# A change to a kernel

A Trainium2 kernel in Tile. Each change is traced through the code before it is run; then its result is given, and at the end why.

## The inputs

From the reference program:

~~~python
D_MODEL = 1024
BATCH = 1
SEQ = 256
DEPTH = 1
GRID_W = 64
CTX_LEN = 256
N_HEADS_M = 4
HEAD_DIM_M = 128
W_M = N_HEADS_M * HEAD_DIM_M
N_HEADS_H = 4
HEAD_DIM_H = 128
W_H = N_HEADS_H * HEAD_DIM_H
CONV_K = 3
CHUNK_M = 64
CHUNK_H = 32
N_EXPERTS = 32
TOP_K = 4
D_EXPERT = D_MODEL
SWIGLU_LIMIT = 7.0
SWIGLU_ALPHA = 1.702
MOE_BLOCK = 256
EPS = 1e-6
SPLIT_SIZES = (2 * W_M, W_M, W_M, W_H, W_H, W_H, 2 * W_H, D_MODEL, D_MODEL, 4 * N_HEADS_M)
SPLIT_POINTS = tuple(np.cumsum(SPLIT_SIZES)[:-1].tolist())
N_IN = int(sum(SPLIT_SIZES))
kernel_name = 'hybrid_mlstm_hgrn2_moe_dit'
_drawn_inputs = setup_inputs
def setup_inputs(seed: int = 0) -> dict:
    key = jax.random.key(seed)
    ks = jax.random.split(key, 32)
    nrm = jax.random.normal
    D, F, E, H = D_MODEL, D_EXPERT, N_EXPERTS, N_HEADS_M
    i_bias = 0.1 * nrm(ks[10], (DEPTH, 2, H))
    f_bias = 3.0 + 3.0 * jax.random.uniform(ks[11], (DEPTH, 2, H))
    b_in = jnp.concatenate([0.02 * nrm(ks[12], (DEPTH, N_IN - 4 * H)),
                            jnp.concatenate([i_bias, f_bias], axis=1).reshape(DEPTH, 4 * H)], axis=-1)
    return {
        'x': nrm(ks[0], (BATCH, SEQ, D)),
        'c': nrm(ks[1], (BATCH, D)),
        'ctx': nrm(ks[2], (BATCH, CTX_LEN, D)),
        'c_ctx': nrm(ks[3], (D,)),
        'w_ada': 0.5 * D ** -0.5 * nrm(ks[4], (DEPTH, D, 6 * D)),
        'b_ada': 0.02 * nrm(ks[5], (DEPTH, 6 * D)),
        'norm_mix_pre': 1.0 + 0.05 * nrm(ks[6], (DEPTH, D)),
        'norm_mix_post': 1.0 + 0.05 * nrm(ks[7], (DEPTH, D)),
        'norm_ffn_pre': 1.0 + 0.05 * nrm(ks[8], (DEPTH, D)),
        'norm_ffn_post': 1.0 + 0.05 * nrm(ks[9], (DEPTH, D)),
        'w_in': D ** -0.5 * nrm(ks[13], (DEPTH, D, N_IN)),
        'b_in': b_in,
        'conv_w': (CONV_K * CONV_K) ** -0.5 * nrm(ks[14], (DEPTH, CONV_K, CONV_K, 2 * W_M)),
        'lb_raw': 0.1 * nrm(ks[15], (DEPTH + 1, 2, W_H)),
        'm_norm': 1.0 + 0.05 * nrm(ks[16], (DEPTH, W_M)),
        'h_norm': 1.0 + 0.05 * nrm(ks[17], (DEPTH, W_H)),
        'w_pa': W_M ** -0.5 * nrm(ks[18], (DEPTH, W_M, D)),
        'w_pb': W_H ** -0.5 * nrm(ks[19], (DEPTH, W_H, D)),
        'w_out': D ** -0.5 * nrm(ks[20], (DEPTH, D, D)),
        'w_router': D ** -0.5 * nrm(ks[21], (DEPTH, D, E)),
        'b_router': 0.01 * nrm(ks[22], (DEPTH, E)),
        'w_gu': D ** -0.5 * nrm(ks[23], (DEPTH, E, D, 2 * F)),
        'b_gu': 0.02 * nrm(ks[24], (DEPTH, E, 2 * F)),
        'w_dn': F ** -0.5 * nrm(ks[25], (DEPTH, E, F, D)),
        'b_dn': 0.02 * nrm(ks[26], (DEPTH, E, D)),
    }
def setup_inputs(seed=0):
    import zlib
    import numpy as np
    out = dict(_drawn_inputs(seed))
    spreads = {}
    factors = {'norm_ffn_post': 3.786, 'lb_raw': 8.0, 'b_router': 4.083, 'b_gu': 8.0, 'b_dn': 8.0}
    for name, (base, spread) in spreads.items():
        noise = np.random.default_rng([zlib.crc32(name.encode()), seed]).standard_normal(out[name].shape)
        drawn = base * np.exp(spread * noise) if base else spread * noise
        out[name] = __import__('jax').numpy.asarray(drawn.astype(out[name].dtype))
    for name, factor in factors.items():
        out[name] = (out[name] * factor).astype(out[name].dtype)
    return out
~~~

## The kernel

This version passes the check below. Parts that the changes do not touch are left out, as marked.

~~~python
from contextlib import ExitStack
import concourse.bass as bass
import concourse.tile as tile
from concourse import mybir
from concourse._compat import with_exitstack
F32 = mybir.dt.float32
F32R = mybir.dt.float32r
BF = mybir.dt.bfloat16
I32 = mybir.dt.int32
U32 = mybir.dt.uint32
AF = mybir.ActivationFunctionType
OP = mybir.AluOpType
AX = mybir.AxisListType
PSUM = bass.MemoryType.PSUM
P = 128
D = 1024
KB = 8
T = 256
NTOK = 512
HM = 4
E = 32
CAP = 64
EPS = 1e-6
BIG = 30000.0
NEG = -1e30
LEVELS = (64, 32, 16, 8, 4, 2, 1)
NTERM = 11
MQ, MK, MV, MO = 0, 512, 1024, 1536
HQ, HI, HG, HF = 2048, 2560, 3072, 3584
GA, GB, MG = 4608, 5632, 6656
C_ID, C_TRI, C_IOT, C_ROW, C_CM = 0, 128, 256, 320, 352
C_LM = C_CM + 256
NCONST = C_LM + NTERM * 32
# ... lines 34 to 44 left out
        same = s // (2 * b) == t // (2 * b)
# ... lines 46 to 54 left out
def layer_kernel(ctx: ExitStack, tc, x, c, ctxt, c_ctx, w_ada, b_ada, n_mix_pre, n_mix_post, n_ffn_pre,
# ... lines 56 to 61 left out
    w_gu, b_gu, w_dn, b_dn = w_gu[0], b_gu[0], w_dn[0], b_dn[0]
    def show(name, ap):
        if dbg is not None and name in dbg:
            nc.gpsimd.dma_start(dbg[name], ap)
    def pool(name, space=None, stack=ctx):
        kw = {} if space is None else {"space": space}
        return stack.enter_context(tc.tile_pool(name=name, bufs=1, reuse_waits="tile", **kw))
    def bcast_rows(vec, n):
        return bass.AP(tensor=vec.tensor, offset=vec.offset, ap=[[0, P], [1, n]])
    cp = pool("cp")
    keep = pool("keep")
    ident = cp.tile([P, P], F32, name="ident")
    tri = cp.tile([P, P], BF, name="tri")
    onb = cp.tile([P, P], BF, name="onb")
    idb = cp.tile([P, P], BF, name="idb")
    iot = cp.tile([P, CAP], F32, name="iot")
    ecol = cp.tile([P, E], F32, name="ecol")
    wr_sb = cp.tile([P, KB, E], F32, name="wr_sb")
    br_sb = cp.tile([P, E], F32, name="br_sb")
    eps = cp.tile([P, 1], F32, name="eps")
    yss = cp.tile([P, 16], F32, name="yss")
    nc.vector.memset(eps, EPS)
    nc.vector.memset(onb, 1.0)
    B_ADA, N_PRE, CV, CCTX, B_IN = 0, 48, 56, 64, 72
    CONV, LB, MN, HN = 0, 72, 88, 92
    g2n = keep.tile([P, D], F32, name="g2n")
    xr = keep.tile([P, 4 * D], F32, name="xr")
    x1, h2 = (xr[:, i * 2 * D:(i + 1) * 2 * D].rearrange("p (c d) -> p c d", c=2) for i in range(2))
    hmh = keep.tile([P, 4 * 512], F32, name="hmh")
# ... lines 91 to 96 left out
    qT = fp.tile([P, HM, T], F32, name="qT")
    kT = fp.tile([P, HM, NTOK], F32, name="kT")
    img = [fp.tile([P, 6, 66], F32, name=f"img{i}") for i in range(2)]
    cim = fp.tile([P, 258], F32, name="cim")
    xh = fp.tile([P, KB, NTOK], F32R, name="xh")
    xl = fp.tile([P, KB, NTOK], F32R, name="xl")
    msk = fp.tile([P, NCONST - C_CM], F32, name="msk")
    cmask = msk[:, 0:256].rearrange("p (d t) -> p d t", d=2)
    lmask = msk[:, 256:].rearrange("p (n t) -> p n t", t=32)
    cols = fp.tile([P, 124], F32, name="cols")
    cols2 = fp.tile([P, 96], F32, name="cols2")
    mgb = fp.tile([P, 2], F32, name="mgb")
    wmg = fp.tile([P, KB, 16], F32, name="wmg")
    bvi = fp.tile([P, 2, 512], F32, name="bvi")
    shc = fp.tile([P, 2, KB], F32, name="shc")
    scc = fp.tile([P, 2, KB], F32, name="scc")
    lb = fp.tile([P, 8], F32, name="lb")
    olb = fp.tile([P, 8], F32, name="olb")
    nb = fp.tile([P, 8], F32, name="nb")
    ss = fp.tile([P, 4], F32, name="ss")
    cs = fp.tile([P, KB, 32], F32, name="cs")
    csig = fp.tile([P, 16], F32, name="csig")
    ada_sb = fp.tile([P, 2, 512], F32, name="ada_sb")
    ringr, ringh, ringl = [front.enter_context(tc.tile_pool(name=n, bufs=b, side="right", reuse_waits="tile"))
                           for n, b in (("ringr", 2), ("ringh", 2), ("ringl", 2))]
    def raw_tile():
        return ringr.tile([P, 2048], F32, name="w", tag="w")
    st = ExitStack()
    sp = pool("sp", stack=st)
    rows = sp.tile([P, P], F32, name="rows")
    rows2 = sp.tile([P, P], F32, name="rows2")
    x_sb = x1
    mrow = sp.tile([P, 512], F32, name="mrow")
    ada_w = [sp.tile([P, 2048], F32, name=f"aw{k}") for k in range(KB)]
# ... lines 131 to 147 left out
    nc.gpsimd.memset(cim, 0.0)
    def ada_load(c0, k):
        w = raw_tile()
        nc.sync.dma_start(w, w_ada[k * P:(k + 1) * P, c0:c0 + 2048])
        return w
    def ada_mm(bank, w, k):
        for j in range(4):
            nc.tensor.matmul(bank[32 * j:32 * j + 32, :], cs[:, k, :], w[:, 512 * j:512 * j + 512],
                             start=(k == 0), stop=(k == KB - 1), skip_group_check=True)
    def mm_bank():
        return psm.tile([P, 512], F32, name="mm", tag="mm", bufs=3)
    def half(w_, k0, nk, c0, n):
        def load():
            w = raw_tile()
            nc.sync.dma_start(w.rearrange("p (k f) -> p k f", f=n),
                              w_[k0 * P:(k0 + nk) * P, c0:c0 + n].rearrange("(k p) f -> p k f", p=P))
            return w
        return load
    def split(w, eng):
        hi = ringh.tile([P, 2048], F32R, name="wh", tag="wh")
        nc.scalar.copy(hi, w)
        lo = ringl.tile([P, 2048], F32R, name="wl", tag="wl")
        eng.tensor_tensor(lo, w, hi.bitcast(F32), op=OP.subtract)
        return hi, lo
    def mm3(o, l_, r_, start, stop):
        nc.tensor.matmul(o, l_[0], r_[0], start=start, stop=False)
        nc.tensor.matmul(o, l_[0], r_[1], start=False, stop=False)
        nc.tensor.matmul(o, l_[1], r_[0], start=False, stop=stop)
    tcol = psm.tile([P, 124], F32, name="tcol", tag="tr", bufs=1)
# ... lines 177 to 181 left out
    tcol2 = psm.tile([P, 96], F32, name="tcol2", tag="O", bufs=1)
# ... lines 183 to 186 left out
    nc.scalar.activation(lb, lb, AF.Sigmoid)
    def rstd_of(dst, src, n):
        nc.scalar.activation(dst, src, AF.Ln, bias=eps, scale=1.0 / n)
        nc.scalar.activation(dst, dst, AF.Exp, scale=-0.5)
    def tokens_T(toks, r, junk):
# ... lines 192 to 195 left out
        for i in range(2):
            nc.vector.tensor_scalar(toks[:, i], toks[:, i], sl[:, i:i + 1], None, op0=OP.mult)
            for g in range(2):
                tp = psm.tile([P, 4, P], F32, name="tp", tag="A", bufs=2)
# ... lines 200 to 206 left out
    def modulate(r):
        for k in range(KB):
            sl = slice(r * T, (r + 1) * T)
            nc.vector.tensor_scalar(xh[:, k, sl], xs[:, k], scc[:, r, k:k + 1], shc[:, r, k:k + 1], op0=OP.mult,
                                    op1=OP.add)
            nc.scalar.activation(xs[:, k], xs[:, k], AF.Identity, scale=scc[:, r, k:k + 1], bias=shc[:, r, k:k + 1])
            nc.vector.tensor_sub(xl[:, k, sl], xs[:, k], xh[:, k, sl].bitcast(F32))
# ... lines 214 to 218 left out
    mt = psm.tile([P, 4, P], F32, name="mt", tag="tr", bufs=1)
# ... lines 220 to 231 left out
    def after(instructions):
        stack = ExitStack()
        for i_ in instructions:
            stack.enter_context(tc.issue_after(i_.ins))
        return stack
    def exp_table(instructions):
        with after(instructions):
            ld = nc.scalar.preload_act_table_set("natural_log_exp_and_others")
        return after([ld])
    def step(n=1):
        for _ in range(n):
            while work:
                try:
                    next(work[0])
                    break
                except StopIteration:
                    work.pop(0)
    def blocks_T(n, *evac):
        def run(hi, lo):
            h3, l3 = (a.rearrange("p (k f) -> p k f", k=KB) for a in (hi, lo))
            for j, ev in enumerate(evac):
                def blk(j=j, ev=ev):
                    b = mm_bank()
                    cs_ = slice(j * P, (j + 1) * P)
                    for k in range(KB):
                        mm3(b[:, 0:n], (h3[:, k, cs_], l3[:, k, cs_]), (xh[:, k, 0:n], xl[:, k, 0:n]), k == 0,
                            k == KB - 1)
                    ev(b)
                yield blk
        return run
    def blocks_N(ev):
        def run(hi, lo):
            h3, l3 = (a.rearrange("p (k f) -> p k f", k=KB) for a in (hi, lo))
            for i in range(2):
                def blk(i=i):
                    b = mm_bank()
                    for c2 in range(2):
                        ts_ = slice((2 * i + c2) * P, (2 * i + c2 + 1) * P)
                        for k in range(KB):
                            mm3(b[:, c2 * 256:(c2 + 1) * 256], (xh[:, k, ts_], xl[:, k, ts_]), (h3[:, k], l3[:, k]),
                                k == 0, k == KB - 1)
                    ev(b, i)
                yield blk
# ... lines 275 to 279 left out
    lf = hp.tile([P, 8, NTOK], F32, name="lf")
    kk = hp.tile([P, 8, NTOK], F32, name="kk")
    hq_ = hg2.enter_context(tc.tile_pool(name="hq_", bufs=1, side="right", reuse_waits="tile"))
    hqT = hq_.tile([P, HM, T], F32, name="hqT")
    hi_sb = hq_.tile([P, 4, 512], F32, name="hi_sb")
    scm = [hq_.tile([P, T], F32, name=f"scm{d}") for d in range(2)]
    cons1 = hq_.tile([P, T], F32, name="cons1")
# ... lines 287 to 291 left out
    pts = psm.tile([P, 4, P], F32, name="pts")
    nc.vector.memset(pts, 0.0)
    def ev_hq(j):
        def ev(b):
            sg = hq_.tile([P, T], F32, name="sg", tag="sg", bufs=2)
            sig.append(nc.scalar.activation(sg, b[:, 0:T], AF.Sigmoid, bias=bi(HQ + j * P)))
            nc.vector.scalar_tensor_tensor(hqT[:, j], b[:, 0:T], bi(HQ + j * P), sg, op0=OP.add, op1=OP.mult)
        return ev
    def ev_hf(r):
        def ev(b):
            sig.append(nc.scalar.activation(lf[:, r], b, AF.Sigmoid, bias=bi(HF + r * P)))
            sig.append(nc.scalar.activation(kk[:, r], b, AF.Sigmoid, bias=nb[:, r:r + 1], scale=-1.0))
        return ev
    def ev_hi(cc):
        def ev(b, i):
            nc.vector.tensor_add(hi_sb[:, 2 * i:2 * i + 2, cc * 256:(cc + 1) * 256], b.rearrange("p (c f) -> p c f", c=2),
                                 bvi[:, 1:2, cc * 256:(cc + 1) * 256].to_broadcast([P, 2, 256]))
        return ev
    def log_f(r):
        nc.scalar.activation(lf[:, r], lf[:, r], AF.Ln, scale=olb[:, r:r + 1], bias=lb[:, r:r + 1])
        nc.vector.tensor_scalar(kk[:, r], kk[:, r], olb[:, r:r + 1], None, op0=OP.mult)
    def hgrn_head(h):
        q = hqT[:, h]
        rl = (h, 4 + h)
        A = hq_.tile([P, 2, T], F32, name="A", tag="A_", bufs=1)
        nc.vector.tensor_tensor_scan(A[:, 0], scm[0], lf[:, rl[0], 0:T], 0.0, OP.mult, OP.add)
        nc.vector.tensor_tensor_scan(A[:, 1, ::-1], scm[1][:, ::-1], lf[:, rl[1], 0:T][:, ::-1], 0.0, OP.mult, OP.add)
        G = hq_.tile([P, 2, T], F32, name="G", tag="G_", bufs=1)
# ... lines 320 to 327 left out
        X = xr[:, 0:14 * T].rearrange("p (d l t) -> p d l t", d=2, t=T)
        Y = hq_.tile([P, 2, 4, P], F32, name="Y", tag="Y", bufs=1)
        q2 = q.rearrange("p (c t) -> p c t", c=2)
        ks = hq_.tile([P, T], F32, name="ks", tag="ks", bufs=1)
# ... lines 332 to 364 left out
        tr = psm.tile([P, 2, 2, P], F32, name="trh", tag="tr", bufs=1)
# ... lines 366 to 368 left out
        kt = hq_.tile([P, 2, 2, P], F32, name="kt", tag="kt", bufs=1)
# ... lines 370 to 372 left out
        so = psm.tile([P, 2, P], F32, name="so", tag="O", bufs=1)
# ... lines 374 to 376 left out
        s0 = hq_.tile([P, 2, P], F32, name="s0", tag="s0", bufs=1)
# ... lines 378 to 380 left out
        for ch in range(2):
# ... lines 382 to 391 left out
        pt = hq_.tile([P, 4, P], F32, name="pt", tag="pt", bufs=1)
        nc.scalar.activation(pt, pts, AF.Identity)
        for ch in range(2):
            db = psm.tile([P, NTERM, 32], F32, name="db", tag="A", bufs=2)
# ... lines 396 to 403 left out
            dm = hq_.tile([P, NTERM, 32], F32, name="dm", tag="dm", bufs=1)
            nc.vector.tensor_mul(dm, db, lmask)
            ds_ = hq_.tile([P, 32], F32, name="ds_", tag="ds_", bufs=2)
# ... lines 407 to 411 left out
        for ch in range(2):
            o = psm.tile([P, P], F32, name="ho_", tag="O", bufs=1)
# ... lines 414 to 443 left out
    M = {}
    def mlstm_pool():
        hg1.close()
        M["stack"] = ExitStack()
        mp = M["mp"] = pool("mp", stack=M["stack"])
        M["v"] = mp.tile([P, 4, HM, P + 1], F32, name="v_sb")
        nc.gpsimd.memset(M["v"][:, :, :, P:P + 1], 1.0)
        M["one"] = mp.tile([R36, NTOK], F32, name="cone")
        nc.gpsimd.memset(M["one"], 1.0)
        for n in ("gi", "gf", "ga", "gb"):
            M[n] = mp.tile([R36, NTOK], F32, name=n + "_")
        M["gcol"] = mp.tile([P, 8, R36], F32, name="gcol")
    def gates():
# ... lines 457 to 460 left out
        wz = mp.tile([P, KB, P], F32R, name="wz", tag="wt0")
        wzl = mp.tile([P, KB, P], F32R, name="wzl", tag="wt1")
# ... lines 463 to 473 left out
        for dst, base, col in ((gi, 0, 0), (gf, 64, 1)):
# ... lines 475 to 491 left out
        tg = psm.tile([P, 8, R36], F32, name="tg", tag="tr", bufs=1)
# ... lines 493 to 497 left out
    def silu_qk():
        sg = hq_.tile([P, 2, NTOK], F32, name="csg", tag="Y")
        n_ = 0
        for h in range(HM):
            for a, n, sc in ((qT[:, h], T, float(P) ** -0.5), (kT[:, h], NTOK, None)):
                g = sg[:, n_ % 2, 0:n]
                n_ += 1
                sig.append(nc.scalar.activation(g, a, AF.Sigmoid))
                if sc is None:
                    nc.vector.tensor_mul(a, a, g)
                else:
                    nc.vector.scalar_tensor_tensor(a, a, sc, g, op0=OP.mult, op1=OP.mult)
    def ev_v(cc):
        def ev(b, i):
            bv = bvi[:, 0:1, cc * 256:(cc + 1) * 256].rearrange("p o (h d) -> p o h d", d=P)
            for c2 in range(2):
                nc.vector.tensor_add(M["v"][:, 2 * i + c2, 2 * cc:2 * cc + 2, 0:P],
                                     b[:, c2 * 256:(c2 + 1) * 256].rearrange("p (h d) -> p h d", d=P), bv[:, 0])
        return ev
    def g_col(d, kind, is_ctx, ch, h):
        if d == 0:
            i = ch if is_ctx else 2 + ch
        else:
            i = 2 + ch if is_ctx else ch
        return M["gcol"][:, 4 * kind + i, 32 * d + h:32 * d + h + 1]
    def mlstm_head(h):
        mp, ga_, v_sb = M["mp"], M["ga"], M["v"]
        sA = psm.tile([P, 2, T], F32, name="sA", tag="A", bufs=2)
        sB = psm.tile([P, 2, T], F32, name="sB", tag="A", bufs=2)
        for ch in range(2):
            nc.tensor.matmul(sA[:, ch], kT[:, h, T + ch * P:T + (ch + 1) * P], qT[:, h], start=True, stop=True)
        for ch in range(2):
            nc.tensor.matmul(sB[:, ch], kT[:, h, ch * P:(ch + 1) * P], qT[:, h], start=True, stop=True)
        mb = psm.tile([P, 2, T], F32, name="mb", tag="tr", bufs=1)
# ... lines 532 to 535 left out
        nm = mp.tile([P, 2, T], F32, name="nm", tag="nm", bufs=1)
        nc.scalar.activation(nm, mb, AF.Identity)
        nx = mp.tile([P, 2, 3, P], F32, name="nx", tag="nx", bufs=1)
# ... lines 539 to 543 left out
        W = []
        for d in range(2):
            wt = mp.tile([P, 7, P], F32, name="wt", tag=f"wt{d}", bufs=1)
# ... lines 547 to 562 left out
        for tch in range(2):
            o = psm.tile([P, 2, P + 1], F32, name="mo_", tag="O", bufs=1)
# ... lines 565 to 573 left out
            den = mp.tile([P, 2], F32, name="den", tag="den", bufs=2)
            dn2 = mp.tile([P, 2], F32, name="dn2", tag="dn2", bufs=2)
# ... lines 576 to 585 left out
    L = {}
    def late_pool():
        hg2.close()
        L["stack"] = ExitStack()
        lp = L["pool"] = L["stack"].enter_context(tc.tile_pool(name="late", bufs=1, side="right", reuse_waits="tile"))
        L["moh"] = lp.tile([P, 2, HM, T], F32, name="gmoh")
        L["mo"], L["hg"] = L["moh"][:, 0], L["moh"][:, 1]
        L["ga"], L["gb"] = (xr[:, i * 2 * D:(i + 1) * 2 * D].rearrange("p (k t) -> p k t", t=T) for i in range(2))
        L["aT"] = lp.tile([P, 2, 2, HM, T], F32R, name="aT")
        for n in ("g1n", "a2"):
            L[n] = lp.tile([P, D], F32, name=n)
        L["s2"] = ada_sb.rearrange("p a b -> p (a b)")
    def ada_rest():
        for i in range(8):
            nc.gpsimd.dma_start(ada_sb[32 * (i % 4):32 * (i % 4) + 1, i // 4, :],
                                b_ada[2048 + 512 * i:2560 + 512 * i].rearrange("(a b) -> a b", a=1))
        for hf in range(2):
            b = mm_bank()
            for k in range(KB):
                ada_mm(b, ada_load(2048 + 2048 * hf, k), k)
                if k % 4 == 3:
                    step()
            nc.vector.tensor_add(ada_sb[:, hf], ada_sb[:, hf], b)
    def ada_rows():
        dr = tc.dram_tile([8, 512], F32, name="dr")
        for hf in range(2):
            nc.sync.dma_start(dr[4 * hf:4 * hf + 4, :], ada_sb[0:P:32, hf])
        for i, (n, vec) in enumerate((("g1n", n_mix_post[0]), ("s2", None), ("a2", n_ffn_pre[0]), ("g2n", n_ffn_post[0]))):
            dst = g2n if n == "g2n" else L[n]
            nc.sync.dma_start(dst, bass.AP(tensor=dr.tensor, offset=dr.offset + 1024 * i, ap=[[0, P], [1, D]]))
            if vec is not None:
                nrm = M["mp"].tile([P, D], F32, name="nrm", tag="wt1")
# ... lines 618 to 620 left out
                else:
                    nc.vector.tensor_mul(dst, dst, nrm)
    def ev_gate(n, c0, blk):
        def ev(b):
            nc.scalar.activation(L[n][:, blk], b[:, 0:T], AF.Identity, bias=bi(c0 + blk * P))
        return ev
    units = []
    def unit(load, run, before=None, after_=None):
        units.append((load, run, before, after_))
    def win(c0):
        return half(w_in, 0, KB, c0, 256)
    def ctx_tokens():
        tokens_T(ctmp[:, 0:2], 1, ctmp[:, 2])
        modulate(1)
# ... lines 635 to 646 left out
    def to_hgrn():
        silu_qk()
        estack.append(exp_table(sig))
        for r in (0, 4, 1, 5, 2, 6, 3, 7):
            log_f(r)
        work.extend(hgrn_head(h) for h in range(HM))
    for cc in range(2):
        unit(win(HI + 256 * cc), blocks_N(ev_hi(cc)), None if cc else to_hgrn, ada_rest if cc else None)
    def to_mlstm():
        step(100)
        mlstm_pool()
        work.append(gates())
        step(2)
    for cc in range(2):
        unit(win(MV + 256 * cc), blocks_N(ev_v(cc)), None if cc else to_mlstm)
    def to_late():
        step(100)
        work.extend(mlstm_head(h) for h in range(HM))
        late_pool()
        ada_rows()
    first = True
    for c0, n, cnt_ in ((HG, "hg", 2), (MO, "mo", 2), (GA, "ga", 4), (GB, "gb", 4)):
# ... lines 669 to 674 left out
    def prep(u):
        n_split[0] += 1
        w = u[0]()
        return split(w, nc.gpsimd if n_split[0] % 3 == 0 else nc.vector)
# ... lines 679 to 681 left out
    def small_loads():
# ... lines 683 to 689 left out
        tmp = hq_.tile([P, 352], F32, name="tmp", tag="Y")
# ... lines 691 to 720 left out
    hj = M["mp"].tile([P, 4 * P], F32, name="hj", tag="nm")
    for i, src in ((1, h_h), (0, h_m)):
        for ch in range(2):
# ... lines 724 to 740 left out
    for i, (src, gate, nrm) in enumerate(((h_m, gmo, MN), (h_h, ghg, HN))):
        for h in range(HM):
            tr = psm.tile([P, 2, P], F32, name="tra", tag="A", bufs=2)
# ... lines 744 to 771 left out
    for q_ in range(4):
        w = merges[4 + q_]()
        if q_ < 2:
            hl_ = [r_.tile([P, 2048], F32R, name="wo", tag=t_) for r_, t_ in ((ringh, "wh"), (ringl, "wl"))]
# ... lines 776 to 783 left out
    ys2 = M["mp"].tile([P, 2, 2], F32, name="ys2")
    yj = M["mp"].tile([P, 512], F32, name="yj", tag="gf")
    for ch in range(2):
        ts_ = slice(ch * P, (ch + 1) * P)
        for hf in range(2):
# ... lines 789 to 795 left out
            nc.vector.tensor_mul(ybuf[:, ch, hs_], b, L["g1n"][:, hs_])
            nc.scalar.activation(yj, b, AF.Square, accum_out=ys2[:, ch, hf:hf + 1])
        r1, r2 = yss[:, ch:ch + 1], yss[:, 2 + ch:3 + ch]
        nc.vector.tensor_add(r1, ys2[:, ch, 0:1], ys2[:, ch, 1:2])
        rstd_of(r1, r1, D)
        nc.vector.scalar_tensor_tensor(x1[:, ch], ybuf[:, ch], r1, x1[:, ch], op0=OP.mult, op1=OP.add)
        nc.scalar.activation(h2[:, ch], x1[:, ch], AF.Square, accum_out=r2)
        rstd_of(r2, r2, D)
        nc.vector.scalar_tensor_tensor(h2[:, ch], x1[:, ch], r2, L["a2"], op0=OP.mult, op1=OP.mult)
        nc.vector.tensor_add(h2[:, ch], h2[:, ch], L["s2"])
    show("h2", h2.rearrange("p a b -> p (a b)"))
# ... lines 807 to 811 left out
    scr = rt.tile([P, 4 * 512], F32, name="scr")
    h2T = scr.rearrange("p (k t) -> p k t", k=KB)
    hb = [rt.tile([P, 2, D], BF, name=f"hb{i}") for i in range(3)]
    bgu = rt.tile([P, 512], F32, name="bgu")
    lg = rt.tile([P, 2, E], F32, name="lg")
    top = rt.tile([P, 2, 8], F32, name="top")
    idx = rt.tile([P, 2, 8], U32, name="idx")
    idf = rt.tile([P, 2, 8], F32, name="idf")
    tw = rt.tile([P, 2, 4], F32, name="tw")
    tsm = rt.tile([P, 2], F32, name="tsm")
    eq = rt.tile([P, 2, 4, E], F32, name="eq")
    wsel = rt.tile([P, 2, E], F32, name="wsel")
    big = rt.tile([P, 2, E], F32, name="big")
    mbf = rt.tile([P, 2, E], BF, name="mbf")
    R = rt.tile([P, 2, E], F32, name="R")
    cnt = rt.tile([P, E], I32, name="cnt")
    cmax = rt.tile([P, 1], I32, name="cmax")
    wT = eq.rearrange("p c j e -> p (c j e)")[0:E]
    wring = pool("wring", stack=moe)
    mo = pool("mo", stack=moe)
    lp = psm.tile([P, 2, E], F32, name="lp", tag="O", bufs=1)
    for ch in range(2):
        sl = slice(ch * P, (ch + 1) * P)
        for g in range(2):
            tr = psm.tile([P, 4, P], F32, name="trr", tag="A", bufs=2)
            for k in range(4):
                nc.tensor.transpose(tr[:, k], h2[:, ch, (4 * g + k) * P:(4 * g + k + 1) * P], ident)
            if g:
                nc.vector.tensor_copy(h2T[:, 4:8, sl], tr)
# ... lines 841 to 851 left out
    shape = [P, 2, 4, E]
    nc.vector.tensor_tensor(eq, ecol[:, None, None, :].to_broadcast(shape), idf[:, :, 0:4, None].to_broadcast(shape),
                            op=OP.is_equal)
    with nc.allow_low_precision("sums of at most one 1"):
        nc.vector.tensor_reduce(mbf, eq.rearrange("p c j e -> p c e j"), AX.X, OP.add)
    rk = psm.tile([P, 3, E], F32, name="rk", tag="tr", bufs=1)
    nc.tensor.matmul(rk[:, 0], tri, mbf[:, 0], start=True, stop=True)
    nc.tensor.matmul(rk[:, 1], onb, mbf[:, 0], start=True, stop=False)
    nc.tensor.matmul(rk[:, 1], tri, mbf[:, 1], start=False, stop=True)
    for ch in range(2):
        nc.tensor.matmul(rk[:, 2], onb, mbf[:, ch], start=(ch == 0), stop=(ch == 1))
    nc.vector.tensor_scalar(big, mbf, -BIG, BIG, op0=OP.mult, op1=OP.add)
    nc.vector.tensor_add(R, rk[:, 0:2], big)
    nc.vector.tensor_copy(cnt, rk[:, 2])
    nc.vector.tensor_reduce(cmax, rk[:, 2], AX.X, OP.max)
    for ch in range(2):
# ... lines 868 to 870 left out
    for ch in range(2):
        nc.scalar.activation(tw[:, ch], top[:, ch, 0:4], AF.Exp, bias=tsm[:, ch:ch + 1])
    estack.pop().close()
    nc.vector.tensor_reduce(tsm, tw, AX.X, OP.add)
    nc.vector.reciprocal(tsm, tsm)
    for ch in range(2):
        nc.vector.tensor_scalar(tw[:, ch], tw[:, ch], tsm[:, ch:ch + 1], None, op0=OP.mult)
    nc.vector.tensor_tensor(eq, eq, tw[:, :, :, None].to_broadcast(shape), op=OP.mult)
    nc.vector.tensor_reduce(wsel, eq.rearrange("p c j e -> p c e j"), AX.X, OP.add)
    wtp = psm.tile([E, T], F32, name="wtp", tag="mm", bufs=3)
    for ch in range(2):
        nc.tensor.transpose(wtp[:, ch * P:(ch + 1) * P], wsel[:, ch], ident)
    nc.vector.tensor_copy(wT, wtp)
    show("R", R.rearrange("p a b -> p (a b)"))
    show("wsel", wsel.rearrange("p a b -> p (a b)"))
    pst.close()
    nc.gpsimd.dma_start(bgu, b_gu.rearrange("e (j f) -> (e j) f", f=512))
    pm = pool("pm", PSUM, moe)
    acc = h2
    hm4 = [hmh[:, i * 512:(i + 1) * 512] for i in range(4)]
    NR = 9
    order = list(range(NR))
    n_chunk = [0]
    def chunk():
        n_chunk[0] += 1
        i = order[(n_chunk[0] - 1) % NR]
        return wring.tile([P, 4096], F32, name="wc", tag=f"c{i}")
    def sum_bias():
        bdn = scr[0:E, D:2 * D]
        nc.gpsimd.dma_start(bdn, b_dn)
        for ch in range(2):
            for hf in range(2):
                b = pm.tile([P, 512], F32, name="b", tag="sc", bufs=2)
                nc.tensor.matmul(b, wT[:, ch * P:(ch + 1) * P], bdn[:, hf * 512:hf * 512 + 512], start=True, stop=True)
                nc.scalar.activation(acc[:, ch, hf * 512:hf * 512 + 512], b, AF.Identity)
    def load_expert(e):
        gu, dn = [], []
        for i in range(4):
            t = chunk().rearrange("p (k f) -> p k f", k=2)
            nc.sync.dma_start(t, w_gu[e, 2 * i * P:(2 * i + 2) * P, :].rearrange("(k p) f -> p k f", p=P))
            gu.append(t)
        for i in range(2):
            t = chunk().rearrange("p (k f) -> p k f", k=4)
            nc.sync.dma_start(t, w_dn[e, 4 * i * P:(4 * i + 4) * P, :].rearrange("(k p) f -> p k f", p=P))
            dn.append(t)
        return gu, dn
    def gather(e, more=""):
        oh = mo.tile([P, 2, CAP], BF, name="oh", tag="oh", bufs=2)
        for ch in range(2):
            nc.vector.tensor_scalar(oh[:, ch], iot, R[:, ch, e:e + 1], None, op0=OP.is_equal)
        xp = pm.tile([P, KB, CAP], F32, name="xp", tag="xp")
        for k in range(KB):
            n = 0
            for ch in range(2):
                for part in hb:
                    nc.tensor.matmul(xp[:, k], part[:, ch, k * P:(k + 1) * P], oh[:, ch], start=(n == 0), stop=(n == 5))
                    n += 1
        if more:
            xg = scr[:, 1536:2048].rearrange("p (k c) -> p k c", k=KB)
        else:
            xg = mo.tile([P, KB, CAP], F32, name="xg", tag="xg", bufs=2)
        nc.scalar.activation(xg, xp, AF.Identity)
        op_ = pm.tile([P, T], BF, name="op_", tag="ot")
        for ch in range(2):
            for g in range(2):
                nc.tensor.transpose(op_[64 * g:64 * g + 64, ch * P:(ch + 1) * P], oh[:, ch], idb)
        ohT = mo.tile([P, T], F32, name="ohT", tag="ohT" + more, bufs=1 if more else 2)
        nc.vector.tensor_copy(ohT, op_)
        return xg, ohT
    def gate_up(e, gu, xg):
        banks = [pm.tile([P, 512], F32, name=n, tag=n) for n in ("pg", "pu")]
        for u in range(2):
            for g in range(2):
                j = 4 * e + 2 * u + g
                nc.tensor.matmul(banks[u][64 * g:64 * g + 64, :], ident[:, j:j + 1].to_broadcast([P, CAP]), bgu,
                                 start=True, stop=False, skip_group_check=True)
        for k in range(KB):
            for u in range(2):
                for g in range(2):
                    c0 = 1024 * u + 512 * g
                    nc.tensor.matmul(banks[u][64 * g:64 * g + 64, :], xg[:, k], gu[k // 2][:, k % 2, c0:c0 + 512],
                                     start=False, stop=(k == KB - 1), skip_group_check=True)
        g, u, s = scr[:, 0:512], scr[:, 512:1024], scr[:, 1024:1536]
        nc.vector.tensor_scalar(g, banks[0], 7.0, None, op0=OP.min)
        nc.scalar.activation(s, g, AF.Sigmoid, scale=1.702)
        nc.vector.tensor_scalar(u, banks[1], 7.0, -7.0, op0=OP.min, op1=OP.max)
        nc.vector.scalar_tensor_tensor(u, u, 1.0, g, op0=OP.add, op1=OP.mult)
        nc.vector.tensor_mul(u, u, s)
        return u
    def act_T(u, more=""):
        tp = pm.tile([P, 4, 2, CAP], F32, name="tpa", tag="tpa")
        for j in range(4):
            nc.tensor.transpose(tp[:, j].rearrange("p g c -> p (g c)"), u[:, j * P:(j + 1) * P], ident)
        aT_ = hm4[3 if more else 2].rearrange("p (j g c) -> p j g c", j=4, g=2)
        nc.scalar.activation(aT_, tp, AF.Identity)
        return aT_
    def down(e, dn, aT_, ohT):
        for hf in range(2):
            b = pm.tile([P, 512], F32, name="dn", tag="dn")
            for j in range(4):
                for g in range(2):
                    nc.tensor.matmul(b[64 * g:64 * g + 64, :], aT_[:, j, g], dn[g][:, j, hf * 512:hf * 512 + 512],
                                     start=(j == 0), stop=(j == 3), skip_group_check=True)
            y = hm4[hf]
            nc.scalar.activation(y, b, AF.Identity)
            for ch in range(2):
                s = pm.tile([P, 512], F32, name="sc", tag="sc", bufs=2)
                nc.tensor.matmul(s, ohT[:, ch * P:(ch + 1) * P], y, start=True, stop=True)
                dst = acc[:, ch, hf * 512:hf * 512 + 512]
                nc.vector.scalar_tensor_tensor(dst, s, wsel[:, ch, e:e + 1], dst, op0=OP.mult, op1=OP.add)
    def down_last(e, dn, aT_, ohT):
        b = pm.tile([P, 512], F32, name="dn", tag="dn")
        for g in range(2):
            for j in range(4):
                for hf in range(2):
                    nc.tensor.matmul(b[64 * hf:64 * hf + 64, :], aT_[:, j, g], dn[g][:, j, hf * 512:hf * 512 + 512],
                                     start=(g == 0 and j == 0), stop=(g == 1 and j == 3), skip_group_check=True)
        y = hm4[0]
        nc.scalar.activation(y, b, AF.Identity)
        for ch in range(2):
            for hf in range(2):
                ps_ = slice(64 * hf, 64 * hf + 64)
                s = pm.tile([P, 512], F32, name="sc", tag="sc", bufs=2)
                nc.tensor.matmul(s, ohT[ps_, ch * P:(ch + 1) * P], y[ps_], start=True, stop=True)
                dst = acc[:, ch, hf * 512:hf * 512 + 512]
                nc.vector.scalar_tensor_tensor(dst, s, wsel[:, ch, e:e + 1], dst, op0=OP.mult, op1=OP.add)
    def count(src):
        return nc.values_load(src, min_val=0, max_val=T)
    def shift(e):
        nc.vector.tensor_scalar(R[:, :, e], R[:, :, e], -float(CAP), None, op0=OP.add)
    nxt = gather(0)
    for e in range(E):
        gu, dn = load_expert(e)
        xg, ohT = nxt
        u = gate_up(e, gu, xg)
        if e == 0:
            sum_bias()
        aT_ = act_T(u)
        if e + 1 < E:
            nxt = gather(e + 1)
        cv = count(cnt[0:1, e:e + 1])
        with tc.If(cv > CAP):
            shift(e)
            xg2, ohT2 = gather(e, "o")
            aT2 = act_T(gate_up(e, gu, xg2), "o")
        (down if e + 1 < E else down_last)(e, dn, aT_, ohT)
        with tc.If(cv > CAP):
            down(e, dn, aT2, ohT2)
    with tc.If(count(cmax[0:1, 0:1]) > 2 * CAP):
        for e in range(E):
            cv = count(cnt[0:1, e:e + 1])
            with tc.If(cv > 2 * CAP):
                gu, dn = load_expert(e)
                for _ in range(2):
                    shift(e)
                    xg, ohT = gather(e)
                    down(e, dn, act_T(gate_up(e, gu, xg)), ohT)
    for ch in range(2):
        nc.scalar.activation(scr[:, 0:D], acc[:, ch], AF.Square, accum_out=yss[:, ch:ch + 1])
        rstd_of(yss[:, ch:ch + 1], yss[:, ch:ch + 1], D)
        nc.vector.scalar_tensor_tensor(acc[:, ch], acc[:, ch], yss[:, ch:ch + 1], g2n, op0=OP.mult, op1=OP.mult)
        nc.vector.tensor_add(x1[:, ch], x1[:, ch], acc[:, ch])
        nc.sync.dma_start(out[ch * P:(ch + 1) * P], x1[:, ch])
    moe.close()
_INS = ["x", "c", "ctx", "c_ctx", "w_ada", "b_ada", "norm_mix_pre", "norm_mix_post", "norm_ffn_pre", "norm_ffn_post",
        "w_in", "b_in", "conv_w", "lb_raw", "m_norm", "h_norm", "w_pa", "w_pb", "w_out", "w_router", "b_router",
        "w_gu", "b_gu", "w_dn", "b_dn"]
_OUTS = [((1, 256, 1024), "float32")]
def kernel(**inputs):
# ... lines 1040 to 1043 left out
    from concourse.bass_utils import run_bass_kernel_spmd as _run
    nc = _bacc.Bacc("TRN2", target_bir_lowering=False, num_devices=1)
    arrays, args = {}, []
    for name in _INS + ["consts"]:
        a = _constants() if name == "consts" else _np.ascontiguousarray(inputs[name])
        arrays[f"in_{name}_dram"] = a
        args.append(nc.dram_tensor(f"in_{name}_dram", a.shape, _mybir.dt.from_np(a.dtype), kind="ExternalInput").ap())
    for i, (shape, dtype) in enumerate(_OUTS):
        dt = _mybir.dt.from_np(_np.dtype(dtype))
        args.append(nc.dram_tensor(f"out_{i}_dram", shape, dt, kind="ExternalOutput").ap())
    with _tile.TileContext(nc) as tc:
        layer_kernel(tc, *args)
    r = _run(nc, [arrays], core_ids=[0])
    return r.results[0]["out_0_dram"]
~~~

## The check

Each version is built for the chip and then run in the instruction-level simulator with its race detector on. The run must end, and the outputs must be finite and agree with the reference within bounds. A version can fail by a data race, a semaphore race, a deadlock, NaN or inf, wrong values, a read of memory that it has not written, or a refusal by the build. The simulator fills memory that was never written with NaN and refuses most reads of bytes that still belong to an earlier tile. Tile gives a tile its slot at its first write; tiles of one tag take their slots in the order in which the code first writes them, while other ready work may be reordered; a deadlock over slots is found when the kernel is built.

## Change 1, to the kernel above

~~~diff
--- before.py
+++ after.py
@@ -903,7 +903,7 @@
                 b = pm.tile([P, 512], F32, name="b", tag="sc", bufs=2)
                 nc.tensor.matmul(b, wT[:, ch * P:(ch + 1) * P], bdn[:, hf * 512:hf * 512 + 512], start=True, stop=True)
                 nc.scalar.activation(acc[:, ch, hf * 512:hf * 512 + 512], b, AF.Identity)
-    def load_expert(e):
+    def load_expert(e, parts=False):
         gu, dn = [], []
         for i in range(4):
             t = chunk().rearrange("p (k f) -> p k f", k=2)
@@ -911,7 +911,10 @@
             gu.append(t)
         for i in range(2):
             t = chunk().rearrange("p (k f) -> p k f", k=4)
-            nc.sync.dma_start(t, w_dn[e, 4 * i * P:(4 * i + 4) * P, :].rearrange("(k p) f -> p k f", p=P))
+            n = 1 if parts and i else 4
+            for j in range(0, 4, n):
+                nc.sync.dma_start(t[:, j:j + n], w_dn[e, (4 * i + j) * P:(4 * i + j + n) * P, :]
+                                  .rearrange("(k p) f -> p k f", p=P))
             dn.append(t)
         return gu, dn
     def gather(e, more=""):
@@ -937,7 +940,7 @@
         ohT = mo.tile([P, T], F32, name="ohT", tag="ohT" + more, bufs=1 if more else 2)
         nc.vector.tensor_copy(ohT, op_)
         return xg, ohT
-    def gate_up(e, gu, xg):
+    def gate_up(e, gu, xg, between=()):
         banks = [pm.tile([P, 512], F32, name=n, tag=n) for n in ("pg", "pu")]
         for u in range(2):
             for g in range(2):
@@ -945,6 +948,8 @@
                 nc.tensor.matmul(banks[u][64 * g:64 * g + 64, :], ident[:, j:j + 1].to_broadcast([P, CAP]), bgu,
                                  start=True, stop=False, skip_group_check=True)
         for k in range(KB):
+            if k in between:
+                between[k]()
             for u in range(2):
                 for g in range(2):
                     c0 = 1024 * u + 512 * g
@@ -964,20 +969,26 @@
         aT_ = hm4[3 if more else 2].rearrange("p (j g c) -> p j g c", j=4, g=2)
         nc.scalar.activation(aT_, tp, AF.Identity)
         return aT_
-    def down(e, dn, aT_, ohT):
+    def down_mm(dn, aT_, hf):
+        b = pm.tile([P, 512], F32, name="dn", tag="dn")
+        for j in range(4):
+            for g in range(2):
+                nc.tensor.matmul(b[64 * g:64 * g + 64, :], aT_[:, j, g], dn[g][:, j, hf * 512:hf * 512 + 512],
+                                 start=(j == 0), stop=(j == 3), skip_group_check=True)
+        nc.scalar.activation(hm4[hf], b, AF.Identity)
+    def scatter(e, ohT, hf):
+        for ch in range(2):
+            s = pm.tile([P, 512], F32, name="sc", tag="sc", bufs=2)
+            nc.tensor.matmul(s, ohT[:, ch * P:(ch + 1) * P], hm4[hf], start=True, stop=True)
+            dst = acc[:, ch, hf * 512:hf * 512 + 512]
+            nc.vector.scalar_tensor_tensor(dst, s, wsel[:, ch, e:e + 1], dst, op0=OP.mult, op1=OP.add)
+    def more_slots(e, gu, dn):
+        shift(e)
+        xg, ohT = gather(e, "o")
+        aT_ = act_T(gate_up(e, gu, xg), "o")
         for hf in range(2):
-            b = pm.tile([P, 512], F32, name="dn", tag="dn")
-            for j in range(4):
-                for g in range(2):
-                    nc.tensor.matmul(b[64 * g:64 * g + 64, :], aT_[:, j, g], dn[g][:, j, hf * 512:hf * 512 + 512],
-                                     start=(j == 0), stop=(j == 3), skip_group_check=True)
-            y = hm4[hf]
-            nc.scalar.activation(y, b, AF.Identity)
-            for ch in range(2):
-                s = pm.tile([P, 512], F32, name="sc", tag="sc", bufs=2)
-                nc.tensor.matmul(s, ohT[:, ch * P:(ch + 1) * P], y, start=True, stop=True)
-                dst = acc[:, ch, hf * 512:hf * 512 + 512]
-                nc.vector.scalar_tensor_tensor(dst, s, wsel[:, ch, e:e + 1], dst, op0=OP.mult, op1=OP.add)
+            down_mm(dn, aT_, hf)
+            scatter(e, ohT, hf)
     def down_last(e, dn, aT_, ohT):
         b = pm.tile([P, 512], F32, name="dn", tag="dn")
         for g in range(2):
@@ -994,42 +1005,47 @@
                 nc.tensor.matmul(s, ohT[ps_, ch * P:(ch + 1) * P], y[ps_], start=True, stop=True)
                 dst = acc[:, ch, hf * 512:hf * 512 + 512]
                 nc.vector.scalar_tensor_tensor(dst, s, wsel[:, ch, e:e + 1], dst, op0=OP.mult, op1=OP.add)
+                nc.scalar.activation(s, dst, AF.Square, accum_out=yss[:, 2 * ch + hf:2 * ch + hf + 1])
     def count(src):
         return nc.values_load(src, min_val=0, max_val=T)
     def shift(e):
         nc.vector.tensor_scalar(R[:, :, e], R[:, :, e], -float(CAP), None, op0=OP.add)
     nxt = gather(0)
+    prev = None
     for e in range(E):
-        gu, dn = load_expert(e)
+        gu, dn = load_expert(e, e == E - 1)
         xg, ohT = nxt
-        u = gate_up(e, gu, xg)
-        if e == 0:
-            sum_bias()
-        aT_ = act_T(u)
+        if prev:
+            pe, pdn, paT, pohT = prev
+            between = {4: lambda: down_mm(pdn, paT, 0), 5: lambda: (scatter(pe, pohT, 0), down_mm(pdn, paT, 1))}
+        else:
+            between = {4: sum_bias}
+        u = gate_up(e, gu, xg, between)
         if e + 1 < E:
             nxt = gather(e + 1)
+        if prev:
+            scatter(pe, pohT, 1)
+        aT_ = act_T(u)
         cv = count(cnt[0:1, e:e + 1])
         with tc.If(cv > CAP):
-            shift(e)
-            xg2, ohT2 = gather(e, "o")
-            aT2 = act_T(gate_up(e, gu, xg2), "o")
-        (down if e + 1 < E else down_last)(e, dn, aT_, ohT)
-        with tc.If(cv > CAP):
-            down(e, dn, aT2, ohT2)
+            more_slots(e, gu, dn)
+        prev = (e, dn, aT_, ohT)
     with tc.If(count(cmax[0:1, 0:1]) > 2 * CAP):
         for e in range(E):
             cv = count(cnt[0:1, e:e + 1])
             with tc.If(cv > 2 * CAP):
                 gu, dn = load_expert(e)
                 for _ in range(2):
-                    shift(e)
-                    xg, ohT = gather(e)
-                    down(e, dn, act_T(gate_up(e, gu, xg)), ohT)
+                    more_slots(e, gu, dn)
+    down_last(*prev)
     for ch in range(2):
-        nc.scalar.activation(scr[:, 0:D], acc[:, ch], AF.Square, accum_out=yss[:, ch:ch + 1])
-        rstd_of(yss[:, ch:ch + 1], yss[:, ch:ch + 1], D)
-        nc.vector.scalar_tensor_tensor(acc[:, ch], acc[:, ch], yss[:, ch:ch + 1], g2n, op0=OP.mult, op1=OP.mult)
-        nc.vector.tensor_add(x1[:, ch], x1[:, ch], acc[:, ch])
+        r = yss[:, 4 + ch:5 + ch]
+        nc.vector.tensor_add(r, yss[:, 2 * ch:2 * ch + 1], yss[:, 2 * ch + 1:2 * ch + 2])
+        rstd_of(r, r, D)
+        for hf in range(2):
+            hs_ = slice(512 * hf, 512 * hf + 512)
+            nc.vector.scalar_tensor_tensor(acc[:, ch, hs_], acc[:, ch, hs_], r, g2n[:, hs_], op0=OP.mult, op1=OP.mult)
+            nc.vector.tensor_add(x1[:, ch, hs_], x1[:, ch, hs_], acc[:, ch, hs_])
         nc.sync.dma_start(out[ch * P:(ch + 1) * P], x1[:, ch])
     moe.close()
 _INS = ["x", "c", "ctx", "c_ctx", "w_ada", "b_ada", "norm_mix_pre", "norm_mix_post", "norm_ffn_pre", "norm_ffn_post",
~~~

### Trace

1. The hunks, in order.
- `load_expert(e, parts)`: for e = 31, `dn[1]` loads in four DMAs, `t[:, j:j+1]`; tags `c0`..`c8` of `wring`.
- `gate_up(..., between)`: callbacks before trips k = 4, 5, inside the open `pg`/`pu` groups.
- `down` splits into `down_mm` (PSUM tag `dn`, writes `hm4[hf]`) and `scatter` (tag `sc`, reads `hm4[hf]`, `ohT`, updates `acc`); `more_slots` bundles the overflow pass.
- `down_last` gains a Square into `s` with `accum_out=yss[:, 2*ch+hf]`.
- Main loop: the down pass of expert e runs during expert e+1; `down_last(*prev)` moves behind the `cmax > 2 * CAP` block.
- Tail: `r = yss[:, 4+ch]`, scaling by halves.

2. Split load. With parts and i = 1, n = 1, j = 0..3: `t[:, j:j+1]` is [128, 1, 1024], the source rows (4+j)·128..(5+j)·128 rearranged with k = 1 match. Otherwise n = 4, j = 0 gives the old DMA. Each element is written once.

3. Ring tags in the main loop. `chunk()` gives chunk number m (from 0) the tag `c{m % 9}`; `wring` comes from `pool`, so `bufs=1`. Expert e takes m = 6e..6e+5.
- e = 0: gu c0..c3, dn c4, c5.
- e = 1: gu c6, c7, c8, c0; dn c1, c2.
- e = 2: gu c3, c4, c5, c6; dn c7, c8.

The pattern repeats every three experts. `load_expert(1)` reuses only tags of gu(0), all read by `gate_up(0)` and the `If` before it. dn(0) on c4, c5 is read in `gate_up(1)` at k = 4, 5, and those tags next go to gu(2), traced afterwards. In general dn(e-1) is m = 6e-2, 6e-1, reused at 6e+7, 6e+8, which belong to expert e+1. Does expert e wait on itself? `gate_up(1)` k = 6, 7 needs `gu[3]` on c0, freed by reads of `gate_up(0)` and its `If`. No cycle here.

4. `ohT`, `bufs=2`. `gather(0)` slot A, `gather(1)` slot B in trip 0. Trip 1: `scatter(0, pohT, 0)` inside `gate_up`, then `nxt = gather(e + 1)` makes `ohT(2)`, then `scatter(pe, pohT, 1)` reads `ohT(0)`. `ohT(1)` is live until trip 2. So `tensor_copy(ohT, op_)` for `ohT(2)` needs slot A, whose last reader is traced after it. Is that a cycle? The last reader is the matmul pair of `scatter(0, ·, 1)`. It needs `hm4[1]` (from `down_mm` at k = 5) and two `sc` tiles. The slots of `sc` are freed by the VectorE updates of `scatter(0, ·, 0)`, traced before the copy. None of this depends on `ohT(2)`, and the copy carries another tag, so Tile may order the ready scatter first. The VectorE updates of half 1 are not readers of `ohT`. This closes, relying on reordering across tags; it repeats for trips 1..30.

5. `hm4`. `act_T(u)` writes `hm4[2]`; `paT` is read at k = 4, 5 of the next `gate_up`, before the next `act_T(u)`. `more_slots` uses `hm4[3]` for its transpose and overwrites `hm4[0]`, `hm4[1]` only after `scatter(pe, pohT, 1)`. `xg` of the overflow pass is `scr[:, 1536:2048]`; `bdn` is `scr[0:E, 1024:2048]`, read by `sum_bias` at k = 4 of trip 0, before `s = scr[:, 1024:1536]` is written. `acc` is first set by `sum_bias`, ahead of any scatter or `If`. These are slices of single tiles, ordered by Tile's access history.

6. PSUM. Tags are `sc` (2), `xp`, `ot`, `pg`, `pu`, `tpa`, `dn`: 8 banks, no new tag. The `start=True` matmuls of `down_mm`, `scatter` and `sum_bias` land in `dn` and `sc`. The Trainium skill (PSUM — Partial Sum Buffer) states that such a matmul clears bits only in the bank that holds its output, so the open groups in `pg`, `pu` keep theirs. The new Square writes fp32 to PSUM from ScalarE, a legal 4-byte write, after `scalar_tensor_tensor` read `s` and wrote `dst`. The lambdas capture `pdn`, `paT`, `pohT` and are called within the same trip.

7. Tail. `yss[:, 0:4]` are written by the four Squares (ch, hf), then summed into columns 4, 5, which are written before `rstd_of` reads them. Each Square reads `dst` after its final update, since `down_last` is now the last contribution. Arithmetic matches the old sum over D.

8. The moved `down_last(*prev)`. `prev = (31, dn, aT_, ohT)`. Expert 31 takes m = 186..191; 186 % 9 = 6, so gu(31) is c6, c7, c8, c0 and dn(31) is c1, c2. These two tiles are now read after the `cmax > 2 * CAP` block. `aT_` (`hm4[2]`) and `ohT(31)` survive it, because `more_slots` uses `hm4[3]` and tag `ohTo`. Do the dn tiles survive? The block is traced whatever the data, and calls `load_expert(e)` for e = 0..31:
- e = 0: m = 192..197, 192 % 9 = 3: c3..c8. No clash.
- e = 1: m = 198..203, 198 % 9 = 0: c0, c1, c2, c3, c4, c5.

So `gu[1]` and `gu[2]` of inner e = 1 are new tiles on c1 and c2, each tag with one slot, held by dn(31). `order = list(range(NR))` is left untouched by the diff; no line restricts the ring for the block.

9. Following it. The DMA into c1 needs the slot; the slot is released when all accessors of `dn[0]` of expert 31 finish; those include the matmuls of `down_last`. Unlike step 4, reordering cannot help: a `tc.If` block is scheduled as one unit, with no interleaving of outside instructions, and `down_last` updates `acc`, which the block's `scatter` calls, traced earlier, also update. Could the matmuls alone move ahead of the block? They write a `dn` PSUM tile, and tiles of that tag are first written in code order, so the block's own `down_mm` tiles come first. Those of inner e = 1 need `gu[1]` on c1. The cycle: load on c1 → release of dn(31) → `down_last` matmuls → earlier `dn` tiles in the block → load on c1. In the old code `down_last` ran in trip 31, before the block, which is the order that was removed. The cycle is in the slot assignment, so the run-time value of `cmax` plays no part.

10. Weighing. Steps 2 to 7 close; step 4 is the tightest of them, and if the reordering there failed, the outcome would also be a slot deadlock. Step 9 is certain on every schedule and arises while the kernel is built, before any simulated read. Forecast: the build finds a deadlock over slots c1 and c2 of `wring`.

Verdict before the run: it deadlocks (chance of passing: 6 in 100).

### Result

The version deadlocked.

~~~text
DeadlockException: Deadlock detected!
Tile wc_14605 (needed by I-14276, BassTileConditionalBlock from kernel.py::1033) is waiting for a slot of tag 'c1' of pool 'wring' (bufs=1); all of that tag's slots are held by wc_14017.
If the tiles on a line above must be live at the same time, raise bufs= for their tag or give some of them another tag.
  line 1070, in kernel: with _tile.TileContext(nc) as tc:
~~~

## Trying a fix

Step 9 found it: `wc_14017`, holding the one slot of `c1` in `wring`, is `dn[0]` of expert 31; `wc_14605` is the block's next tile there. The block needs a ring without c1 and c2; moving `down_last` back would make its Squares read unfinished sums.

~~~diff
--- before.py
+++ after.py
@@ -894,5 +894,5 @@
     def chunk():
         n_chunk[0] += 1
-        i = order[(n_chunk[0] - 1) % NR]
+        i = order[(n_chunk[0] - 1) % len(order)]
         return wring.tile([P, 4096], F32, name="wc", tag=f"c{i}")
     def sum_bias():
@@ -1031,4 +1031,6 @@
             more_slots(e, gu, dn)
         prev = (e, dn, aT_, ohT)
+    held = [(n_chunk[0] - j) % NR for j in (1, 2)]
+    order[:] = [i for i in order if i not in held]
     with tc.If(count(cmax[0:1, 0:1]) > 2 * CAP):
         for e in range(E):
~~~

At the block `n_chunk[0]` is 192, so `held` is 2 and 1, and c0 and c3 to c8 remain: seven tags for the six tiles of one `load_expert`. Their older readers are all traced before the block or in earlier inner experts. No tile is added, and main-loop tags stay the same. The remaining risk is a fault hidden behind the first, in the scatter order of step 4 or in the new Square into `s`; both looked sound, so a pass is likely. Chance of passing: 90 in 100.

The patched version passed the check.

The run confirms that with c1 and c2 withheld the kernel builds and passes, though it was not run on a chip. It does not show whether the `cmax > 2 * CAP` block was taken at run time. The patch cures the fault: no tile of the block needs a slot that expert 31's `dn` tiles hold. It gives up two of the block's nine ring tags, so the block reuses each of the other seven sooner.

## Why change 1 failed

A tag with `bufs=1` gives its slot to a new tile only after every use of the old one. A `tc.If` block is scheduled as one unit, so it cannot wait in the middle for a reader outside it. The matmuls of `down_last` cannot go ahead of the block either, because they write a tile of PSUM tag `dn`, whose tiles are first written in code order, and the block's `dn` tiles come earlier. Before the change, every read of expert 31's two `dn` tiles, in `down_last` and in the `If` after it, was traced in trip 31, ahead of the block.

On a chip. The build stops while the instructions are being ordered, so no program exists and nothing reaches a chip.

The trace in hindsight. Steps 8 and 9 decided it, and the message bears them out. The message has the whole conditional block waiting for the slot and does not show step 9's path through PSUM tag `dn`. That path follows from the order of first writes within a tag, and the argument needs it: the block being one unit does not by itself keep the matmuls of `down_last` from going first, and neither does `acc`, which they do not touch. Step 4's doubt over `ohT` is settled: the patched version keeps `bufs=2` for the main `ohT`, and `gather(e + 1)` before `scatter(pe, pohT, 1)`, and it builds and passes.

To carry over. When a tile's last read is moved past a `tc.If` block, compute the tags that the block allocates, whether or not it is taken at run time. If the block needs a slot that the tile still holds and its tag has no other slot to give, the build deadlocks unless that last read can still be ordered ahead of the whole block.
